# A change to a kernel

A Trainium2 kernel in Tile. Each change is traced through the code before it is run; then its result is given, and at the end why.

## The inputs

From the reference program:

~~~python
D_MODEL = 1024
BATCH = 1
SEQ = 256
DEPTH = 2
GRID_W = 64
CTX_LEN = 256
BRANCH_W = 512
N_BRANCH = 3
ATT_HEADS = 4
ATT_DH = 64
ATT_DV = 2 * ATT_DH
ATT_QK = ATT_HEADS * 2 * ATT_DH
Q_BLOCK = 128
ROPE_BASE = 10000.0
LRU_BLOCKS = 8
LRU_BS = BRANCH_W // LRU_BLOCKS
LRU_C = 8.0
CONV_W = 4
SSD_HEADDIM = 64
SSD_HEADS = BRANCH_W // SSD_HEADDIM
SSD_GROUPS = 2
SSD_HPG = SSD_HEADS // SSD_GROUPS
SSD_STATE = 128
SSD_CHUNK = 128
SSD_XBC = BRANCH_W + 2 * SSD_GROUPS * SSD_STATE
N_DIR = 2
N_EXPERTS = 64
TOP_K = 8
N_GROUPS = 8
TOPK_GROUPS = 4
EXPERT_F = 256
SHARED_F = 256
ROUTED_SCALE = 2.5
MOE_BLOCK = 128
DN_ALPHA = (2 * DEPTH) ** 0.25
DN_BETA = (8 * DEPTH) ** -0.25
LN_EPS = 1e-5
RMS_EPS = 1e-6
IN_WIDTHS = (ATT_QK, ATT_QK, ATT_HEADS * ATT_DV,
             BRANCH_W, BRANCH_W,
             BRANCH_W, SSD_XBC, N_DIR * SSD_HEADS,
             N_BRANCH * D_MODEL)
IN_SPLITS = tuple(int(s) for s in np.cumsum(IN_WIDTHS)[:-1])
IN_TOTAL = int(sum(IN_WIDTHS))
~~~

The reference program's inputs, by name, type and shape:

~~~text
x: float32 [1, 256, 1024]
c: float32 [1, 1024]
ctx: float32 [1, 256, 1024]
c_ctx: float32 [1024]
w_mod: float32 [2, 1024, 6144]
b_mod: float32 [2, 6144]
w_in: float32 [2, 1024, 7184]
lam_q: float32 [2, 2, 64]
lam_k: float32 [2, 2, 64]
attn_norm_g: float32 [2, 4, 128]
lru_conv_w: float32 [2, 4, 512]
lru_conv_b: float32 [2, 512]
lru_wa: float32 [2, 2, 8, 64, 64]
lru_ba: float32 [2, 2, 512]
lru_wi: float32 [2, 2, 8, 64, 64]
lru_bi: float32 [2, 2, 512]
lru_lambda: float32 [2, 2, 512]
ssd_conv_w: float32 [2, 4, 1024]
ssd_conv_b: float32 [2, 1024]
ssd_dt_bias: float32 [2, 2, 8]
ssd_a_log: float32 [2, 2, 8]
ssd_d: float32 [2, 8]
ssd_norm_g: float32 [2, 512]
w_branch: float32 [2, 3, 512, 1024]
w_out: float32 [2, 1024, 1024]
ln1_g: float32 [2, 1024]
ln1_b: float32 [2, 1024]
w_router: float32 [2, 1024, 64]
router_bias: float32 [2, 64]
w_up: float32 [2, 64, 1024, 512]
w_down: float32 [2, 64, 256, 1024]
ws_up: float32 [2, 1024, 512]
ws_down: float32 [2, 256, 1024]
ln2_g: float32 [2, 1024]
ln2_b: float32 [2, 1024]
~~~

## The kernel

This version passes the check below. Parts that the changes do not touch are left out, as marked.

~~~python
import math
from contextlib import ExitStack
import concourse.bass as bass
import concourse.tile as tile
from concourse import mybir
from concourse._compat import with_exitstack
from concourse.masks import make_identity
F32 = mybir.dt.float32
F32R = mybir.dt.float32r
I32 = mybir.dt.int32
AF = mybir.ActivationFunctionType
OP = mybir.AluOpType
AX = mybir.AxisListType
DEBUG = False
STOP = ""
P = 128
D = 1024
KD = D // P
SEQ = 256
CTX = 256
T = SEQ + CTX
DEPTH = 2
NE = 64
TOPK = 8
ALPHA = (2 * DEPTH) ** 0.25
LN_EPS = 1e-5
RMS_EPS = 1e-6
ROUTED = 2.5
C_Q, C_K, C_V, C_LX, C_LG, C_Z, C_XBC, C_DT, C_G = 0, 512, 1024, 1536, 2048, 2560, 3072, 4096, 4112
BIG = 1.0e30
SLOTS = {n: i for i, n in enumerate(
    ("H0", "H1", "L0", "L1", "WR0", "WR1", "WH0", "WH1", "WL0", "WL1", "WM", "XA", "XB", "U",
     "Q", "K", "V", "YD", "M0", "M1"))}
SWAP = {0: 14, 1: 15, 2: 16, 3: 17, 14: 0, 15: 1, 16: 2, 17: 3}
FIXED = 3
OVER = (0, -1)
CAPS = (((11, 128), (19, 104), (27, 88), (35, 80), (42, 72)), ((7, 128), (14, 96)))
EXTRA = ({}, {3: 64})
STEP_US = (2.3, 2.0)
def row_bc(ap, n, offset=0):
    return bass.AP(tensor=ap.tensor, offset=ap.offset + offset, ap=[[0, P], [1, n]])
def fold(ap, shape):
    if len(shape) == 2:
        return ap.rearrange("p (a b) -> p a b", a=shape[0])
    if len(shape) == 3:
        return ap.rearrange("p (a b c) -> p a b c", a=shape[0], b=shape[1])
    return ap
class Cells:
    def __init__(self, pool, name, n, size):
        self.pool, self.name, self.size, self.cur = pool, name, size, [None] * n
    def get(self, i, dt):
        if self.cur[i] is None or self.cur[i][1] is not dt:
            name = f"{self.name}{i}"
            self.cur[i] = (self.pool.tile([P, self.size], dt, name=name, tag=name), dt)
        return self.cur[i][0]
    def __getitem__(self, i):
        if isinstance(i, slice):
            return [self.get(j, F32) for j in range(i.start, i.stop)]
        return self.get(i, F32)
class Side:
    def __init__(self):
        self.q, self.credit, self.step = [], 0.0, 2.3
        self.slow, self.slow_credit, self.slow_step = None, 0.0, 9.0
    def add(self, g):
        self.q.append(g)
        return g
    def one(self):
        g = self.q.pop(0)
        try:
            next(g)
        except StopIteration:
            return
        self.q.append(g)
    def pump(self, us):
        self.slow_credit += us
        if self.slow is not None and self.slow_credit >= self.slow_step:
            self.slow_credit -= self.slow_step
            if next(self.slow, 0) == 0:
                self.slow = None
        self.credit += us
        while self.credit >= self.step:
            self.credit -= self.step
            if self.q:
                self.one()
    def need(self, *gens):
        while any(g in self.q for g in gens):
            for g in gens:
                if g in self.q:
                    try:
                        next(g)
                    except StopIteration:
                        self.q.remove(g)
    def finish(self):
        while self.slow is not None:
            if next(self.slow, 0) == 0:
                self.slow = None
            if self.q:
                self.one()
        while self.q:
            self.one()
@with_exitstack
def tile_kernel(ctx: ExitStack, tc: tile.TileContext, A: dict, out: bass.AP):
    nc = tc.nc
    V, S, G, PE, SP = nc.vector, nc.scalar, nc.gpsimd, nc.tensor, nc.sync
    def ddump(name, shape):
        return nc.dram_tensor("dbg_" + name, shape, F32, kind="ExternalOutput").ap() if DEBUG else None
    dram = ctx.enter_context(tc.tile_pool(name="dram", bufs=1, space=bass.MemoryType.DRAM))
    big = ctx.enter_context(tc.tile_pool(name="big", bufs=1))
    cp = ctx.enter_context(tc.tile_pool(name="cp", bufs=1))
    wk = ctx.enter_context(tc.tile_pool(name="wk", bufs=2))
    ps = ctx.enter_context(tc.tile_pool(name="ps", bufs=1, space=bass.MemoryType.PSUM))
    slots = Cells(big, "s", len(SLOTS), 2048)
    tt = Cells(big, "t", 13, 512)
    tms = [big.tile([P, 512], F32, name=f"tm{i}") for i in range(3)]
    banks = {"mm": [ps.tile([P, 512], F32, name=f"mm{i}") for i in range(2)],
             "sd": [ps.tile([P, 512], F32, name=f"sd{i}") for i in range(4)],
             "tr": [ps.tile([P, 512], F32, name=f"tr{i}") for i in range(2)]}
    turn = {"mm": 0, "sd": 0, "tr": 0, "tm": 0}
    def bank(k):
        b = banks[k][turn[k] % len(banks[k])]
        turn[k] += 1
        return b
    def tmp():
        turn["tm"] += 1
        return tms[turn["tm"] % 3]
    def view(t, off, shape):
        n = 1
        for s in shape:
            n *= s
        return fold(t[:, off:off + n], shape)
    def slot(l, name, shape, dt=F32, off=0):
        i = SLOTS[name]
        return view(slots.get(SWAP.get(i, i) if l else i, dt), off, shape)
    ident = cp.tile([P, P], F32, name="ident")
    make_identity(nc, ident)
    ones = cp.tile([P, P], F32, name="ones")
    V.memset(ones, 1.0)
    col_i = cp.tile([P, 256], F32, name="col_i")
    G.iota(col_i, pattern=[[1, 256]], base=0, channel_multiplier=0, allow_small_or_imprecise_dtypes=True)
    row_i = cp.tile([P, 1], F32, name="row_i")
    G.iota(row_i, pattern=[[0, 1]], base=0, channel_multiplier=1, allow_small_or_imprecise_dtypes=True)
    m_le, m_ge, m_gt, m_lt = [cp.tile([P, P], F32, name=f"mask{i}") for i in range(4)]
    for m, op in ((m_le, OP.is_ge), (m_ge, OP.is_le), (m_gt, OP.is_lt), (m_lt, OP.is_gt)):
        V.tensor_scalar(m, col_i[:, :P], row_i, None, op0=op)
    rowtok = cp.tile([P, 4], F32, name="rowtok")
    G.iota(rowtok, pattern=[[P, 4]], base=1, channel_multiplier=1, allow_small_or_imprecise_dtypes=True)
    tri8 = cp.tile([P, 8, 8], F32, name="tri8")
    G.iota(tri8, pattern=[[-1, 8], [1, 8]], base=0, channel_multiplier=0, allow_small_or_imprecise_dtypes=True)
    V.tensor_scalar(tri8, tri8, 0.0, None, op0=OP.is_lt)
    mhalf = cp.tile([P, 2], F32, name="mhalf")
    V.memset(mhalf, -0.5)
    pick = cp.tile([P, 16], F32, name="pick")
    V.tensor_reduce(pick, ident.rearrange("p (j m) -> p m j", m=32)[:, 0:16, :], axis=AX.X, op=OP.add)
    def rsqrt_small(o, i, scale, eps, n):
        V.tensor_scalar(o, i, scale, eps, op0=OP.mult, op1=OP.add)
        G.tensor_tensor(o, o, mhalf[:, :n], op=OP.pow)
    def row_loads(srcs, tile_, eng):
        o = 0
        for a in srcs:
            eng.dma_start(tile_[o:o + a.shape[0], :], a)
            o += a.shape[0]
        return o
    def turn_rows(rows, n, name):
        p = bank("tr")
        PE.transpose(p[:, :n], rows[:n, :], ident[:n, :n])
        t = cp.tile([P, n], F32, name=name)
        V.tensor_copy(t, p[:, :n])
        return t
# ... lines 169 to 171 left out
        V.tensor_tensor(e, e, i, op=OP.min)
        S.activation(e, e, AF.Exp)
        V.tensor_scalar(w, e, 2.0, None, op0=OP.add)
# ... lines 175 to 182 left out
        V.scalar_tensor_tensor(o, i, 0.0, e, op0=OP.max, op1=OP.add)
# ... lines 184 to 186 left out
    modc = [cp.tile([P, 48, 2], F32, name=f"modc{l}") for l in range(DEPTH)]
# ... lines 188 to 190 left out
    sT = cp.tile([P, KD, 32], F32, name="sT")
    V.memset(sT, 0.0)
    def mod_load(lc, w):
        l, c = lc
        SP.dma_start(w, A["w_mod"][l, :, c * 256:(c + 1) * 256].rearrange("(k p) f -> p k f", p=P))
    def mod_rows(w):
        p = bank("tr")
        for k in range(KD):
            j = k % 4
            PE.matmul(p[32 * j:32 * j + 32, :256], sT[:, k, :], w[:, k, :], start=k < 4, stop=k >= 4,
                      tile_position=(0, 32 * j))
        rows = wk.tile([P, 256], F32, name="mrows", tag="ra")
        S.activation(rows, p[:, :256], AF.Copy)
        return rows
    def mod_cols(lc, rows):
        l, c = lc
        p = bank("tr")
        for j in range(2):
            PE.matmul(p[:, 2 * j:2 * j + 2], rows[:, j * P:(j + 1) * P], pick[:, 0:2], start=True, stop=True)
        V.scalar_tensor_tensor(modc[l][:, 2 * c:2 * c + 2, :], p[:, :4].rearrange("p (j s) -> p j s", s=2),
                               1.0 if c // 4 in (1, 4) else 0.0,
                               bm[l][:, 2 * c:2 * c + 2, None].to_broadcast([P, 2, 2]), op0=OP.add, op1=OP.add)
# ... lines 213 to 227 left out
    def mod_row(dst, l, which, s):
        for h in range(2):
            p = bank("tr")
            for k in range(4):
                PE.transpose(p[:, k * P:(k + 1) * P],
                             modc[l][:, which * 8 + h * 4 + k, s:s + 1].to_broadcast([P, P]), ident)
            S.activation(dst[:, h * 512:(h + 1) * 512], p, AF.Copy)
            yield
# ... lines 236 to 250 left out
    sg0 = wk.tile([P, 16], F32, name="sg0", bufs=1)
# ... lines 252 to 255 left out
    rope = cp.tile([P, 2, 64], F32, name="rope")
    nsin = cp.tile([P, 2, 32], F32, name="nsin")
    LP = [None, None]
    def params(l, eng):
        q = {}
        rows = wk.tile([P, P], F32, name="rows", bufs=1)
# ... lines 262 to 277 left out
        sm = cp.tile([P, 40], F32, name=f"sm{l}")
# ... lines 279 to 282 left out
        lqm = wk.tile([P, 2], F32, name="ls", bufs=1)
# ... lines 284 to 308 left out
        spt = wk.tile([P, 32], F32, name="spt", bufs=1)
        neg = spt[:, 24:32]
        V.tensor_scalar(neg, pc[:, 36:44], -1.0, None, op0=OP.mult)
        nl = cp.tile([P, 2, 8], F32, name=f"nl{l}")
# ... lines 313 to 319 left out
        nlam = cp.tile([P, 1], F32, name=f"nlam{l}")
# ... lines 321 to 326 left out
    def hT_views(l):
        hi = [slot(l, n, (4, T), F32R) for n in ("H0", "H1")]
        lo = [slot(l, n, (4, T), F32R) for n in ("L0", "L1")]
        return lambda s, k: (hi, lo)[s][k // 4][:, k % 4, :]
    side = Side()
    state = {}
    dt = cp.tile([P, 4, 16], F32, name="dt")
    av = cp.tile([P, 4, 16], F32, name="av")
    dec = cp.tile([P, 4, 6, 8], F32, name="dec")
    class Main:
        def __init__(self, l, cols):
            self.l, self.cols, self.hl, self.raw, self.nl, self.ns = l, cols, {}, {}, 0, 0
        def load(self, upto):
            while self.nl < min(upto + 1, len(self.cols)):
                i = self.nl
                w = slot(self.l, f"WR{i % 2}", (KD, 256))
                c0 = self.cols[i]
                SP.dma_start(w, A["w_in"][self.l, :, c0:c0 + 256].rearrange("(k p) f -> p k f", p=P))
                self.raw[i] = w
                self.nl += 1
        def split(self, upto):
            while self.ns < min(upto + 1, len(self.cols)):
                i = self.ns
                w = self.raw.pop(i)
                hi = slot(self.l, f"WH{i % 2}", (KD, 256), F32R)
                lo = slot(self.l, f"WL{i % 2}", (KD, 256), F32R)
                for k in (0, 4):
                    S.activation(hi[:, k:k + 4, :], w[:, k:k + 4, :], AF.Copy)
                    V.tensor_sub(lo[:, k:k + 4, :], w[:, k:k + 4, :], hi[:, k:k + 4, :].bitcast(F32))
                self.hl[i] = (hi, lo)
                self.ns += 1
                self.load(self.ns + 1)
        def start(self):
            self.load(1)
        def next(self, i):
            self.split(i + 1)
            return self.hl.pop(i)
    def mixer(l, main, order, hT, pre, late):
        last = l == DEPTH - 1
        prm = LP[l]
        nb = 2 if last else 4
        TL = nb * P
        dts = view(tt[11], 0, (4, 16))
        masks = ((m_le, m_gt), (m_ge, m_lt))
        xA, xB = slot(l, "XA", (4, T)), slot(l, "XB", (4, T))
        u = slot(l, "U", (4, T))
        qT, kT, vt = slot(l, "Q", (4, TL)), slot(l, "K", (4, T)), slot(l, "V", (4, 512))
        yd = slot(l, "YD", (nb, 512))
        mgs = [slot(l, n, (4, TL)) for n in ("M0", "M1")]
        mg = lambda j: mgs[j // 4][:, j % 4, :]
        ya, yb, yc = [slot(l, n, (4, TL)) for n in ("XA", "U", "XB")]
        bd = slot(l, "M1", (2, 2, 256), off=1024)
        for i, nm in enumerate(("lru_wa", "lru_wi")):
            for d in range(2):
                src = A[nm][l, d].rearrange("(c two) k j -> two k c j", two=2)
                for h in range(2):
                    SP.dma_start(bd[h * 64:(h + 1) * 64, i, d, :].rearrange("p (c j) -> p c j", c=4), src[h])
        def xt(n):
            return xA[:, n, :] if n < 4 else xB[:, n - 4, :]
        def feat(w, j, n, p=None):
            p = bank("mm")
            c = slice(j * P, (j + 1) * P)
            for k in range(KD):
                PE.matmul(p[:, :n], w[0][:, k, c], hT(0, k)[:, :n], start=k == 0, stop=False)
                PE.matmul(p[:, :n], w[0][:, k, c], hT(1, k)[:, :n], start=False, stop=False)
                PE.matmul(p[:, :n], w[1][:, k, c], hT(0, k)[:, :n], start=False, stop=k == KD - 1)
            return p
        def tok(w, b, n=256):
            p = bank("mm")
            c = slice(b * P, (b + 1) * P)
            for k in range(KD):
                PE.matmul(p[:, :n], hT(0, k)[:, c], w[0][:, k, :n], start=k == 0, stop=False)
                PE.matmul(p[:, :n], hT(0, k)[:, c], w[1][:, k, :n], start=False, stop=False)
                PE.matmul(p[:, :n], hT(1, k)[:, c], w[0][:, k, :n], start=False, stop=k == KD - 1)
            return p
        def conv(o, p, cw, cb, n):
            S.activation(o, p, AF.Identity, bias=cb[:, n:n + 1], scale=cw[:, 2, n:n + 1])
            ov = o.rearrange("p (s t) -> p s t", s=2)
            pv = p.rearrange("p (s t) -> p s t", s=2)
            for j in (0, 1, 3):
                d = j - 2
                lo, hi = max(0, -d), 256 - max(0, d)
                V.scalar_tensor_tensor(ov[:, :, lo:hi], pv[:, :, lo + d:hi + d], cw[:, j, n:n + 1],
                                       ov[:, :, lo:hi], op0=OP.mult, op1=OP.add)
        def h8(ap):
            return ap.rearrange("p (h q) -> p h q", h=8)
        gt = [slot(l, "M0", (4, 512))[:, i, :] for i in range(4)] + [slot(l, "M1", (4, 512))[:, i, :] for i in range(2)]
        def lru_unit(n):
            for d in range(2):
# ... lines 416 to 441 left out
        def lru():
            for n in range(4):
                while n == 2 and "lx" not in state:
                    yield
                yield from lru_unit(n)
# ... lines 447 to 449 left out
        def ssd_block(b):
# ... lines 451 to 463 left out
            bt = wk.tile([P, 256], F32, name="bt", tag="rb", bufs=1)
# ... lines 465 to 505 left out
            for g in range(2):
                for d in range(2):
                    E = ams[2 * g + d]
# ... lines 509 to 520 left out
        def ssd_carry(d, b, s):
            t = tt[10 + d]
            V.tensor_mul(h8(t), h8(s), dec[:, b, 3 * d + 2, :, None].to_broadcast([P, 8, 64]))
            G.tensor_tensor(stt[d][b], stt[d][b], t, op=OP.add)
            return stt[d][b]
        def ssd_off(d, b):
            if b >= nb:
                return
            tk = slice(b * P, (b + 1) * P)
            p = bank("sd")
            for g in range(2):
                PE.matmul(p[:, g * 256:(g + 1) * 256], xt(6 + g)[:, tk], Sin[d][b][:, g * 256:(g + 1) * 256],
                          start=True, stop=True)
            t = tt[10 + d]
            V.tensor_mul(h8(t), h8(p), dec[:, b, 3 * d, :, None].to_broadcast([P, 8, 64]))
            G.tensor_tensor(yd[:, b, :], yd[:, b, :], t, op=OP.add)
# ... lines 537 to 562 left out
        def ssd_norm(b):
            tk = slice(b * P, (b + 1) * P)
            ss = wk.tile([P, 2], F32, name="ss", bufs=5)
# ... lines 566 to 580 left out
        def att_unit(h, b, e):
# ... lines 582 to 584 left out
            nm = wk.tile([P, 2], F32, name="nm", bufs=5)
            dn = wk.tile([P, 2], F32, name="dn", bufs=5)
# ... lines 587 to 612 left out
            ss = wk.tile([P, 1], F32, name="ass", bufs=5)
# ... lines 614 to 622 left out
        def att_worker(w):
            while units or "qkv" not in state:
                if not units:
                    yield
                    continue
                h, b = units.pop(0)
                yield from att_unit(h, b, tt[2 * w:2 * w + 2])
        wb = {}
        def load_wb(i):
            br, jq = divmod(i, 4)
            if i >= 12:
                return
            wb[i] = []
            for h in range(2):
                t = view(tt[9 + 2 * (i % 2) + h], 0, (2, 256))
                br_ = (1, 2, 0)[br]
                SP.dma_start(t, A["w_branch"][l, br_, h * 256:(h + 1) * 256, jq * 256:(jq + 1) * 256]
                             .rearrange("(k p) f -> p k f", p=P))
                wb[i].append(t)
        nw = TL / 512 * 5.2
        state.clear()
        LN = {}
        pend = []
        def flush():
            while pend:
                dst, r = pend.pop(0)
                pt = bank("tr")
                for h in range(2):
                    PE.transpose(pt[:, h * P:(h + 1) * P], r[:, h * P:(h + 1) * P], ident)
                V.tensor_copy(dst, pt[:, :256].rearrange("p (h t) -> p h t", h=2))
        for i, (kind, arg) in enumerate(order):
            w = main.next(i)
            if kind == "lx":
                for j in range(2):
                    n = 2 * arg + j
                    p = feat(w, j, T)
                    conv(u[:, n, :], p, prm["lcw"], prm["lcb"], n)
                    side.pump(5.2)
                if arg == 0:
                    g_lru = side.add(lru())
                else:
                    state["lx"] = 1
            elif kind == "xbc":
                if arg == 0:
                    wd = view(tt[8], 0, (KD, 32))
                    V.memset(wd, 0.0)
                    SP.dma_start(wd[:, :, :16], A["w_in"][l, :, C_DT:C_DT + 16].rearrange("(k p) f -> p k f", p=P))
                for j in range(2):
                    n = 2 * arg + j
                    p = feat(w, j, T)
                    conv(xt(n), p, prm["scw"], prm["scb"], n)
                    sg = tmp()
                    S.activation(sg, xt(n), AF.Sigmoid)
                    G.tensor_tensor(xt(n), xt(n), sg, op=OP.mult)
                    side.pump(5.2)
                if arg == 1:
                    p = bank("sd")
                    for q in range(2):
                        for k in range(KD):
                            c = 32 * (k % 4)
                            PE.matmul(p[c:c + 32, :], wd[:, k, :], hT(q, k).bitcast(F32), start=q == 0 and k < 4,
                                      stop=q == 1 and k >= 4, tile_position=(0, c))
                    S.activation(tt[9], p, AF.Copy)
                if arg == 2:
                    p = bank("sd")
                    for b in range(4):
                        PE.matmul(p[:, b * 16:(b + 1) * 16], tt[9][:, b * P:(b + 1) * P], pick, start=True, stop=True)
                    V.tensor_add(dts, p[:, :64].rearrange("p (b h) -> p b h", b=4),
                                 prm["dtb"][:, None, :].to_broadcast([P, 4, 16]))
                if arg == 3:
                    g_ssd = side.add(ssd())
            elif kind in "qk":
                if late and kind == "k" and arg == 0:
                    side.add(late)
                dst = (qT if kind == "q" else kT)[:, 2 * arg:2 * arg + 2, :]
# ... lines 698 to 713 left out
            elif kind == "v":
                for b in range(4):
                    p = tok(w, b)
                    S.activation(vt[:, b, arg * 256:(arg + 1) * 256], p[:, :256], AF.Copy)
                    flush()
                    side.pump(2.6)
                units += [(2 * arg + h, b) for b in range(nb) for h in range(2)]
                if arg == 1:
                    state["qkv"] = 1
            elif kind == "lg":
                side.need(g_lru)
                for j in range(2):
                    n = 2 * arg + j
                    p = feat(w, j, TL)
                    gl = tmp()
                    S.activation(gl[:, :TL], p[:, :TL], AF.Gelu_apprx_tanh)
                    G.tensor_tensor(yb[:, n, :], yb[:, n, :], gl[:, :TL], op=OP.mult)
                    side.pump(nw)
            elif kind == "z":
                side.need(g_ssd)
                for b in range(nb):
                    p = tok(w, b)[:, :256]
                    c = slice(arg * 256, (arg + 1) * 256)
                    z = tmp()
                    S.activation(z[:, :256], p, AF.Sigmoid)
                    V.tensor_mul(z[:, :256], z[:, :256], p)
                    G.tensor_tensor(yd[:, b, c], yd[:, b, c], z[:, :256], op=OP.mult)
                    if arg == 1:
                        LN.setdefault("norm", []).append(side.add(ssd_norm(b)))
                    side.pump(2.6)
            else:
                br, jq = arg
                ib = 4 * (1, 2, 0).index(br) + jq
                if ib == 0:
# ... lines 748 to 753 left out
                    side.need(*LN["att"])
                    pre()
                load_wb(ib + 1)
                y = (ya, yb, yc)[br]
                for jj in range(2):
                    j = jq * 2 + jj
                    p = feat(w, jj, TL)
                    g = tmp()
                    S.activation(g[:, :TL], p[:, :TL], AF.Sigmoid)
                    p2 = bank("mm")
                    for k in range(4):
                        PE.matmul(p2[:, :TL], wb[ib][k // 2][:, k % 2, jj * P:(jj + 1) * P], y[:, k, :],
                                  start=k == 0, stop=k == 3)
                    if br == 1:
                        V.tensor_mul(mg(j), g[:, :TL], p2[:, :TL])
                    else:
                        V.tensor_mul(g[:, :TL], g[:, :TL], p2[:, :TL])
                        G.tensor_tensor(mg(j), mg(j), g[:, :TL], op=OP.add)
                    side.pump(nw * 1.65)
        side.finish()
        if DEBUG:
            for nm, y in (("ya", ya), ("yb", yb), ("yc", yc)):
                o = ddump(nm + "T" + str(l), [512, TL])
                SP.dma_start(o.rearrange("(n p) t -> p n t", p=P), y)
        return mg
    def normalize(halves, mrow, xres, t):
        for h in range(2):
            c = slice(h * 512, (h + 1) * 512)
            V.tensor_mul(t[:, c], halves[h], mrow[:, c])
        st = wk.tile([P, 2, 6], F32, name="ln_st")
        for h in range(2):
            c = slice(h * 512, (h + 1) * 512)
            V.scalar_tensor_tensor(t[:, c], xres[h], ALPHA, t[:, c], op0=OP.mult, op1=OP.add)
            V.bn_stats(st[:, h, :], t[:, c])
        mv = wk.tile([P, 4], F32, name="ln_mv")
        V.bn_aggr(mv[:, 0:2], st.rearrange("p a b -> p (a b)"))
        rsqrt_small(mv[:, 2:3], mv[:, 1:2], 1.0, LN_EPS, 1)
        return mv
    def layer_norm(o, halves, mrow, xres, grow, brow, t):
        mv = normalize(halves, mrow, xres, t)
        V.scalar_tensor_tensor(t, t, mv[:, 0:1], grow, op0=OP.subtract, op1=OP.mult)
        V.scalar_tensor_tensor(o, t, mv[:, 2:3], brow, op0=OP.mult, op1=OP.add)
    def rows_dma(dst, ap):
        SP.dma_start(dst, row_bc(ap, D))
    def sublayer2(l, mg, R):
        last = l == DEPTH - 1
        nb = 2 if last else 4
        TL = nb * P
        xr = lambda b: slot(l, f"H{b // 2}", (2, D))[:, b % 2, :]
        h2 = [slot(l, ("L0", "L1")[i], (4, TL)) if not last else slot(l, "H1", (4, TL), off=1024 * i) for i in range(2)]
        h2T = lambda k: h2[k // 4][:, k % 4, :]
        h2d = dram.tile([TL, D], F32, name=f"h2d{l}")
        accs = [] if last else [dram.tile([TL + P, D], F32, name=f"acc{i}") for i in range(2)]
        ring = ["WL0", "Q", "K", "V", "YD", "M0", "M1", "WH0", "WH1", "WR0", "WR1", "WL1"]
        if last:
            ring.insert(1, "L0")
        def load(name, src, shape):
            w = slot(l, name, shape)
            SP.dma_start(w, src.rearrange("(k p) f -> p k f", p=P))
            return w
# ... lines 814 to 817 left out
        valw = view(tt[11], 0, (NE, nb, 2))
        wr = view(tt[8], 0, (KD, NE))
        SP.dma_start(wr, A["w_router"][l].rearrange("(k p) e -> p k e", p=P))
        rb = wk.tile([P, 256], F32, name="rbias", tag="rb", bufs=1)[:, :NE]
# ... lines 822 to 824 left out
        shw = []
        if not last:
            z = tt[2]
            V.memset(z, 0.0)
            for h in range(2):
                c = slice(h * 512, (h + 1) * 512)
                SP.dma_start(accs[1][:, c].rearrange("(b p) d -> p b d", p=P), z[:, None, :].to_broadcast([P, nb + 1, 512]))
                SP.dma_start(accs[0][TL:, c], z)
        hvs = {}
        def w_out(b):
            hv = hvs[b] = []
            for h in range(2):
                SP.dma_start(xres[b % 2][h], xd[b][:, h * 512:(h + 1) * 512])
            for h in range(2):
                p = bank("mm")
                for q in range(2):
                    for k in range(KD):
                        PE.matmul(p[:, q * 256:(q + 1) * 256], mg(k)[:, b * P:(b + 1) * P], R["wo"][2 * h + q][:, k, :],
                                  start=k == 0, stop=k == KD - 1)
                hv.append(p)
        def norm1(b):
            layer_norm(xr(b), hvs.pop(b), R["m2"][b // 2], xres[b % 2], R["g1"], R["b1"], tln[b % 2])
            t = tln[b % 2]
            G.tensor_tensor(t, xr(b), R["m4"][b // 2], op=OP.mult)
            G.tensor_tensor(t, t, R["m3"][b // 2], op=OP.add)
            SP.dma_start(h2d[b * P:(b + 1) * P, :], t)
# ... lines 851 to 864 left out
        def router(b):
            p = bank("tr")
            for k in range(KD):
                PE.matmul(p[:, :NE], h2T(k)[:, b * P:(b + 1) * P], wr[:, k, :], start=k == 0, stop=k == KD - 1)
            S.activation(sc[:, b, :], p[:, :NE], AF.Sigmoid)
        def route(b0):
# ... lines 871 to 878 left out
            gs = wk.tile([P, n, 8], F32, name="gs", bufs=1)
# ... lines 880 to 888 left out
            gm = wk.tile([P, n, 8], F32, name="gm", bufs=1)
# ... lines 890 to 896 left out
            t8 = wk.tile([P, n, 8], F32, name="t8", bufs=1)
# ... lines 898 to 902 left out
        def places(b0):
# ... lines 904 to 910 left out
            wsum = wk.tile([P, n], F32, name="wsum", bufs=1)
# ... lines 912 to 919 left out
        def swiglu_act(p, n=P):
            a = tmp()
            S.activation(a[:n, :256], p[:n, :256], AF.Sigmoid)
            V.tensor_mul(a[:n, :256], a[:n, :256], p[:n, :256])
            V.tensor_mul(a[:n, :256], a[:n, :256], p[:n, 256:])
            return a
        def act_T(a, kind, n=P):
            p = bank(kind)
            for j in range(2):
                PE.transpose(p[:, j * P:j * P + n], a[:n, j * P:(j + 1) * P], ident[:n, :n])
            return p
        def shared_up(b):
            p = acc_ps[2 + b] if last else bank("sd")
            for k in range(KD):
                PE.matmul(p, h2T(k)[:, b * P:(b + 1) * P], shw[k // 4][:, k % 4, :], start=k == 0, stop=k == KD - 1)
            return swiglu_act(p)
        def shared_down(b, a):
            p = act_T(a, "tr")
            S.activation(a[:, 256:], p[:, :256], AF.Copy)
            aT = a[:, 256:].rearrange("p (k n) -> p k n", k=2)
            for h in range(2):
                p = acc_ps[2 * b + h] if last else bank("sd")
                for k in range(2):
                    PE.matmul(p, aT[:, k, :], shw[2][:, k, h * 512:(h + 1) * 512], start=k == 0, stop=k == 1 and not last)
                if not last:
                    y = tt[6 + h]
                    S.activation(y, p, AF.Copy)
                    SP.dma_start(accs[0][b * P:(b + 1) * P, h * 512:(h + 1) * 512], y)
# ... lines 948 to 966 left out
        NUN = len(units)
# ... lines 968 to 997 left out
        def used():
            i = pos[1]
            pos[1] += 1
            done.update(c for c in stages[i] if until[c] == i)
            fill()
# ... lines 1003 to 1108 left out
        trash = cp.tile([P, 1], F32, name=f"trash{l}")
# ... lines 1110 to 1117 left out
        def halves(t):
            R = units[t][2]
            return [(r, slice(R * i, R * i + R), (0, R * i) if len(units[t][0]) > 1 else None) for i, r in enumerate(units[t][0])]
        def select(t, n, mms):
# ... lines 1122 to 1125 left out
            tr_ = wk.tile([P, 1], F32, name="ixt", bufs=2)
            si = wk.tile([P, 1], I32, name="si", bufs=8)
            wc = wk.tile([P, 1], F32, name="wc", bufs=8)
# ... lines 1129 to 1132 left out
            if len(mms) > 1 and not last:
# ... lines 1134 to 1137 left out
                si2 = wk.tile([P, 1], I32, name="si2", bufs=4)
# ... lines 1139 to 1141 left out
            if last:
                tk = wk.tile([P, 1], F32, name="tkc", bufs=8)
                V.tensor_scalar(tk[:n], p[:n, 0:1], -1.0, None, op0=OP.add)
                toks[t] = tk
        def gather(t, X, n):
            G.indirect_dma_start(out=X[:n, :], out_offset=None, in_=h2d[:, :],
                                 in_offset=bass.IndirectOffsetOnAxis(ap=idx[t][0][:n, :1], axis=0),
                                 bounds_check=TL - 1, oob_is_err=False)
        def one_hot(t):
            OH = view(tt[(8, 6)[t % 2]], 0, (nb, P))
            rk, base, R = units[t]
            if len(rk) > 1:
                V.tensor_tensor(OH.rearrange("p b (i n) -> p b i n", i=2),
                                col_i[:, None, None, :R].to_broadcast([P, nb, 2, R]),
                                posm[:, rk[0]:rk[0] + 2, :].rearrange("p i b -> p b i")[:, :, :, None]
                                .to_broadcast([P, nb, 2, R]), op=OP.is_equal)
            else:
                V.tensor_tensor(OH[:, :, :R], col_i[:, None, base:base + R].to_broadcast([P, nb, R]),
                                posm[:, rk[0], :, None].to_broadcast([P, nb, R]), op=OP.is_equal)
            return OH
        def pick_tokens(t, OH):
            select(t, rows(t), [(rs, OH, valw[:, r], tp) for r, rs, tp in halves(t)])
            gather(t, Xb[t % len(Xb)], rows(t))
        XT = lambda t, h: view(tt[2 * (t % 2) + h], 0, (4, P))
        def turn_x(t, h):
            X, n = Xb[t % len(Xb)], rows(t)
            p = bank("tr")
            for k in range(4):
                PE.transpose(p[:, k * P:k * P + n], X[:n, (4 * h + k) * P:(4 * h + k + 1) * P], ident[:n, :n])
            pv = p.rearrange("p (k n) -> p k n", k=4)[:, :, :n]
            if h:
                V.tensor_copy(XT(t, h)[:, :, :n], pv)
            else:
                S.activation(XT(t, h)[:, :, :n], pv, AF.Copy)
        def up(t, p):
            for k in range(KD):
                for r, rs, tp in halves(t):
                    PE.matmul(p[rs, :], XT(t, k // 4)[:, k % 4, rs], W[r, k // 4][:, k % 4, :], start=k == 0,
                              stop=k == KD - 1, tile_position=tp)
            used()
        def turn_a(t):
            a, n = acts[t], rows(t)
            p = act_T(a, "tr" if last else "sd", n)
            acts[t] = fold(a[:, 256:], (2, P))
            S.activation(acts[t][:, :, :n], fold(p[:, :256], (2, P))[:, :, :n], AF.Copy)
        def down(t, h, p):
            a = acts[t]
            for k in range(2):
                for r, rs, tp in halves(t):
                    PE.matmul(p[rs, :], a[:, k, rs], W[r, 2][:, k, h * 512:(h + 1) * 512], start=k == 0, stop=k == 1,
                              tile_position=tp)
            if h:
                used()
        turn["acc"] = 0
        def scatter(y, si, rs):
            G.indirect_dma_start(out=accs[turn["acc"] % 2][:, :],
                                 out_offset=bass.IndirectOffsetOnAxis(ap=si[:rs.stop - rs.start, :1], axis=0),
                                 in_=y[rs, :], in_offset=None, bounds_check=TL + P - 1, oob_is_err=True, compute_op=OP.add)
            turn["acc"] += 1
# ... lines 1201 to 1214 left out
        def down_split(t):
            wc, n = wcs.pop(t), rows(t)
            for h in range(2):
                c = slice(h * 512, (h + 1) * 512)
                p = bank("mm")
                down(t, h, p)
                S.activation(ysp[0][:n, c], p[:n, :], AF.Copy, scale=wc[:n])
                V.scalar_tensor_tensor(ysp[1][:n, c], p[:n, :], wc[:n], ysp[0][:n, c].bitcast(F32), op0=OP.mult,
                                       op1=OP.subtract)
            acts.pop(t)
        def spread(t):
            s = wk.tile([P, 256], F32R, name="sprd", tag="rb", bufs=1)
            n = rows(t)
            V.tensor_scalar(s[:n], col_i[:n], toks.pop(t)[:n], None, op0=OP.is_equal)
            return s
        def combine(t, s, stop=False):
            n = rows(t)
            for b in range(2):
                for h in range(2):
                    c = slice(h * 512, (h + 1) * 512)
                    for q in range(2):
                        PE.matmul(acc_ps[2 * b + h], s[:n, b * P:(b + 1) * P], ysp[q][:n, c], start=False,
                                  stop=stop and q == 1)
        def overflow(t):
            live = {ring[chunks.index(c) % len(ring)] for c in W if c not in done}
            spare = [n for n in ring if n not in live]
            X1, y = [Xb[(NUN + i) % len(Xb)] for i in range(2)]
            nu = nc.values_load(eui[0:1, 2 * nu_max:2 * nu_max + 1], min_val=0, max_val=nu_max)
            with tc.For_i(0, nu) as i:
                r = nc.values_load(eui[0:1, bass.ds(i, 1)], min_val=0, max_val=NE - 1)
                e = nc.values_load(eui[0:1, bass.ds(i + nu_max, 1)], min_val=0, max_val=NE - 1)
                wu = [slot(l, n, (4, 512)) for n in spare[:2]]
                wd = slot(l, spare[2], (2, D))
                for h in range(2):
                    SP.dma_start(wu[h], A["w_up"][l, bass.ds(e, 1), h * 512:(h + 1) * 512, :]
                                 .rearrange("o (k p) f -> p (o k) f", p=P))
                SP.dma_start(wd, A["w_down"][l, bass.ds(e, 1)].rearrange("o (k p) f -> p (o k) f", p=P))
                pcol = wk.tile([P, nb, 1], F32, name="pcol", bufs=1)
                V.tensor_copy(pcol, posm[:, bass.ds(r, 1), :].rearrange("p o b -> p b o"))
                bse = wk.tile([P, 1], F32, name="bse", bufs=1)
                V.tensor_copy(bse, eu[:, bass.ds(i, 1)])
                V.tensor_scalar(pcol, pcol, bse, None, op0=OP.subtract)
                vw = wk.tile([P, nb, 2], F32, name="vw", bufs=1)
                V.tensor_copy(vw, valw[:, bass.ds(r, 1), :, :].rearrange("p o b c -> p (o b) c"))
                OH = view(tt[8], 0, (nb, P))
                V.tensor_tensor(OH, col_i[:, None, :P].to_broadcast([P, nb, P]), pcol.to_broadcast([P, nb, P]),
                                op=OP.is_equal)
                select(NUN, P, [(slice(0, P), OH, vw, None)])
                gather(NUN, X1, P)
                xt_ = [XT(t, h) for h in range(2)]
                for h in range(2):
                    p = bank("tr")
                    for k in range(4):
                        PE.transpose(p[:, k * P:(k + 1) * P], X1[:, (4 * h + k) * P:(4 * h + k + 1) * P], ident)
                    S.activation(xt_[h], p.rearrange("p (k n) -> p k n", k=4), AF.Copy)
                p = bank("mm")
                for k in range(KD):
                    PE.matmul(p, xt_[k // 4][:, k % 4, :], wu[k // 4][:, k % 4, :], start=k == 0, stop=k == KD - 1)
                a = swiglu_act(p)
                p = act_T(a, "tr")
                S.activation(a[:, 256:], p[:, :256], AF.Copy)
                aT = fold(a[:, 256:], (2, P))
                if last:
                    sv = tt[9][:, :256]
                    V.tensor_scalar(sv, col_i, toks[NUN], None, op0=OP.is_equal)
                for h in range(2):
                    c = slice(h * 512, (h + 1) * 512)
                    p = bank("mm")
                    for k in range(2):
                        PE.matmul(p, aT[:, k, :], wd[:, k, c], start=k == 0, stop=k == 1)
                    S.activation(y[:, c], p, AF.Copy, scale=wcs[NUN])
                    if last:
                        for b in range(2):
                            PE.matmul(acc_ps[2 * b + h], sv[:, b * P:(b + 1) * P], y[:, c], start=False, stop=False)
                if not last:
                    G.indirect_dma_start(out=accs[0][:, :],
                                         out_offset=bass.IndirectOffsetOnAxis(ap=idx[NUN][0][:, :1], axis=0),
                                         in_=y, in_offset=None, bounds_check=TL + P - 1, oob_is_err=True,
                                         compute_op=OP.add)
        PF = len(Xb) - 1
# ... lines 1295 to 1304 left out
        for t in range(NUN + 1):
            OH = None
# ... lines 1307 to 1313 left out
            if t + PF < NUN:
                OH = one_hot(t + PF)
            if t < NUN:
                p = bank("mm")
                up(t, p)
                acts[t] = swiglu_act(p, rows(t))
            if not last:
                if t:
                    down_scatter(t - 1)
                else:
                    used()
                if t + 1 < NUN:
                    turn_x(t + 1, 0)
                    turn_x(t + 1, 1)
                if OH is not None:
                    pick_tokens(t + PF, OH)
                if t < NUN:
                    turn_a(t)
            else:
                if t + 1 < NUN:
                    turn_x(t + 1, 0)
                if t and t < NUN:
                    combine(t - 1, s)
                if t < NUN:
                    turn_a(t)
                if OH is not None:
                    pick_tokens(t + PF, OH)
            if t == OVER[l] + NUN:
                overflow(t)
            if t == 4:
                overflow_tables()
            if t == 10:
                fin = fin_rows(l)
            if fin and t > 10 and t % 2:
                next(fin, None)
        if last:
            combine(NUN - 1, s, True)
        return xr, accs, acc_ps
    FR = {}
    def fin_rows(l):
        last = l == DEPTH - 1
# ... lines 1355 to 1378 left out
            def rows():
                for s in range(nst):
                    yield from mod_row(m2[s], l, 2, s)
            side.add(rows())
        return go
    def late_rows(l):
        nst = 1 if l == DEPTH - 1 else 2
        R["m4"] = [slot(l, "WH0", (2, D))[:, i, :] for i in range(nst)]
        R["m3"] = [slot(l, "WH1", (2, D))[:, i, :] for i in range(nst)]
        for s in range(nst):
            for which, dst in ((4, R["m4"][s]), (3, R["m3"][s])):
                for _ in mod_row(dst, l, which, s):
                    pass
    R = {}
    CO = {"lx": (C_LX, 256), "xbc": (C_XBC, 256), "q": (C_Q, 256), "k": (C_K, 256), "v": (C_V, 256),
# ... lines 1394 to 1400 left out
    mains = [Main(l, cols) for l in range(DEPTH)]
# ... lines 1402 to 1404 left out
    hT = hT_views(0)
    xb, xf = [None] * KD, [None] * KD
    def x_turn(k):
        xb[k] = bank("sd")
        for b in range(4):
            PE.transpose(xb[k][:, b * P:(b + 1) * P], x0[b][:, k * P:(k + 1) * P], ident)
    def x_mod(k):
        f = xf[k] = tmp()
        S.activation(f[:, :SEQ], xb[k][:, :SEQ], AF.Identity, bias=modc[0][:, k, 0:1], scale=modc[0][:, 8 + k, 0:1])
        V.tensor_scalar(f[:, SEQ:], xb[k][:, SEQ:], modc[0][:, 8 + k, 1:2], modc[0][:, k, 1:2], op0=OP.mult, op1=OP.add)
    def x_split(k):
        S.activation(hT(0, k), xf[k], AF.Copy)
        V.tensor_sub(hT(1, k), xf[k], hT(0, k).bitcast(F32))
# ... lines 1418 to 1437 left out
    for l in range(DEPTH):
        last = l == DEPTH - 1
        nb = 2 if last else 4
        side.step = STEP_US[l]
        mg = mixer(l, mains[l], order, hT, before_merge(l), pg1 if l == 0 else None)
        if STOP == f"mix{l}":
            return
        late_rows(l)
        if not last:
            mul, add = modc[1][:, 8:16, :], modc[1][:, 0:8, :]
            t = view(tt[12], 0, (KD, 2))
            V.tensor_mul(t, mul, LP[1]["lb"][:, :, None].to_broadcast([P, KD, 2]))
            V.tensor_add(add, add, t)
            V.tensor_mul(mul, mul, LP[1]["lg"][:, :, None].to_broadcast([P, KD, 2]))
        xr, accs, acc_ps = sublayer2(l, mg, R)
        if STOP == f"moe{l}":
# ... lines 1454 to 1457 left out
                x_ = xr(b)
                layer_norm(x_, acc_ps[2 * b:2 * b + 2], FR["m5"][0], [x_[:, :512], x_[:, 512:]], FR["g2"], FR["b2"], tln[b])
                SP.dma_start(out.rearrange("o (b p) d -> p (o b) d", p=P)[:, b, :], x_)
            continue
        xsd = dram.tile([SEQ, D], F32, name="xsd")
        hT = hT_views(1)
        a01 = [[slot(l, n, (2, D))[:, i, :] for i in range(2)] for n in ("U", "WM", "M0", "M1")]
        for b in range(nb):
            for i in range(2):
                SP.dma_start(a01[b][i], accs[i][b * P:(b + 1) * P, :])
            if b == 1:
                mains[1].start()
        def norm_rows(b):
            a, x_ = a01[b], xr(b)
            G.tensor_tensor(a[0], a[0], a[1], op=OP.add)
            mv = normalize([a[0][:, :512], a[0][:, 512:]], FR["m5"][b // 2], [x_[:, :512], x_[:, 512:]], a[0])
            V.tensor_scalar(x_, a[0], mv[:, 0:1], mv[:, 2:3], op0=OP.subtract, op1=OP.mult)
        def norm_turn(b):
            x_, s = xr(b), b // 2
            for h in range(2):
                p = bank("tr")
                for k in range(4):
                    PE.transpose(p[:, k * P:(k + 1) * P], x_[:, (4 * h + k) * P:(4 * h + k + 1) * P], ident)
                f = tmp()
                for k in range(4):
                    kk = 4 * h + k
                    S.activation(f[:, k * P:(k + 1) * P], p[:, k * P:(k + 1) * P], AF.Identity,
                                 bias=modc[1][:, kk, s:s + 1], scale=modc[1][:, 8 + kk, s:s + 1])
                fv = f.rearrange("p (k n) -> p k n", k=4)
                tk = slice(b * P, (b + 1) * P)
                hi = slot(1, f"H{h}", (4, T), F32R)[:, :, tk]
                lo = slot(1, f"L{h}", (4, T), F32R)[:, :, tk]
                S.activation(hi, fv, AF.Copy)
                (G if h == 0 else V).tensor_tensor(lo, fv, hi.bitcast(F32), op=OP.subtract)
        for b in range(nb + 1):
            if b < nb:
                norm_rows(b)
            if b == 3:
                mains[1].split(0)
            if b:
                norm_turn(b - 1)
        for b in range(2):
            x_ = xr(b)
            G.tensor_tensor(x_, x_, FR["g2"], op=OP.mult)
            G.tensor_tensor(x_, x_, FR["b2"], op=OP.add)
            SP.dma_start(xsd[b * P:(b + 1) * P, :], x_)
        xd = [xsd[b * P:(b + 1) * P, :] for b in range(2)]
_INS = ["x", "c", "ctx", "c_ctx", "w_mod", "b_mod", "w_in", "lam_q", "lam_k", "attn_norm_g",
# ... lines 1506 to 1509 left out
_OUTS = [((1, SEQ, D), "float32")]
def _rope_table():
    import numpy as np
    t = np.arange(SEQ)
    inv = (10000.0 ** (-np.arange(16, dtype=np.float32) / np.float32(16))).astype(np.float32)
    ang = np.concatenate([(t // 64).astype(np.float32)[:, None] * inv,
                          (t % 64).astype(np.float32)[:, None] * inv], axis=-1)
    return np.concatenate([np.cos(ang), np.sin(ang)], axis=-1).astype(np.float32)
def kernel(**inputs):
# ... lines 1519 to 1525 left out
    for name in _INS + ["c_rope"]:
        a = _rope_table() if name == "c_rope" else _np.ascontiguousarray(inputs[name])
        arrays[f"in_{name}_dram"] = a
        A[name] = nc.dram_tensor(f"in_{name}_dram", a.shape, _mybir.dt.from_np(a.dtype), kind="ExternalInput").ap()
    shape, dtype = _OUTS[0]
    out = nc.dram_tensor("out_0_dram", shape, _mybir.dt.from_np(_np.dtype(dtype)), kind="ExternalOutput").ap()
# ... lines 1532 to 1536 left out
~~~

## The check

Each version is built for the chip and then run in the instruction-level simulator with its race detector on. The run must end, and the outputs must be finite and agree with the reference within bounds. A version can fail by a data race, a semaphore race, a deadlock, NaN or inf, wrong values, a read of memory that it has not written, or a refusal by the build. The simulator fills memory that was never written with NaN and refuses most reads of bytes that still belong to an earlier tile. Tile gives a tile its slot at its first write; tiles of one tag take their slots in the order in which the code first writes them, while other ready work may be reordered; a deadlock over slots is found when the kernel is built.

## Change 1, to the kernel above

~~~diff
--- before.py
+++ after.py
@@ -31,7 +31,7 @@
 SLOTS = {n: i for i, n in enumerate(
     ("H0", "H1", "L0", "L1", "WR0", "WR1", "WH0", "WH1", "WL0", "WL1", "WM", "XA", "XB", "U",
      "Q", "K", "V", "YD", "M0", "M1"))}
-SWAP = {0: 14, 1: 15, 2: 16, 3: 17, 14: 0, 15: 1, 16: 2, 17: 3}
+SWAP = {0: 14, 1: 15, 2: 16, 3: 17, 4: 18, 5: 19, 14: 0, 15: 1, 16: 2, 17: 3, 18: 4, 19: 5}
 FIXED = 3
 OVER = (0, -1)
 CAPS = (((11, 128), (19, 104), (27, 88), (35, 80), (42, 72)), ((7, 128), (14, 96)))
@@ -361,6 +361,13 @@
         def next(self, i):
             self.split(i + 1)
             return self.hl.pop(i)
+    def feat(hT, w, j, t0, t1, p):
+        c = slice(j * P, (j + 1) * P)
+        for k in range(KD):
+            PE.matmul(p[:, t0:t1], w[0][:, k, c], hT(0, k)[:, t0:t1], start=k == 0, stop=False)
+            PE.matmul(p[:, t0:t1], w[0][:, k, c], hT(1, k)[:, t0:t1], start=False, stop=False)
+            PE.matmul(p[:, t0:t1], w[1][:, k, c], hT(0, k)[:, t0:t1], start=False, stop=k == KD - 1)
+        return p
     def mixer(l, main, order, hT, pre, late):
         last = l == DEPTH - 1
         prm = LP[l]
@@ -383,14 +390,6 @@
                     SP.dma_start(bd[h * 64:(h + 1) * 64, i, d, :].rearrange("p (c j) -> p c j", c=4), src[h])
         def xt(n):
             return xA[:, n, :] if n < 4 else xB[:, n - 4, :]
-        def feat(w, j, n, p=None):
-            p = bank("mm")
-            c = slice(j * P, (j + 1) * P)
-            for k in range(KD):
-                PE.matmul(p[:, :n], w[0][:, k, c], hT(0, k)[:, :n], start=k == 0, stop=False)
-                PE.matmul(p[:, :n], w[0][:, k, c], hT(1, k)[:, :n], start=False, stop=False)
-                PE.matmul(p[:, :n], w[1][:, k, c], hT(0, k)[:, :n], start=False, stop=k == KD - 1)
-            return p
         def tok(w, b, n=256):
             p = bank("mm")
             c = slice(b * P, (b + 1) * P)
@@ -640,7 +639,8 @@
                              .rearrange("(k p) f -> p k f", p=P))
                 wb[i].append(t)
         nw = TL / 512 * 5.2
-        state.clear()
+        state.pop("lx", 0)
+        state.pop("qkv", 0)
         LN = {}
         pend = []
         def flush():
@@ -655,7 +655,7 @@
             if kind == "lx":
                 for j in range(2):
                     n = 2 * arg + j
-                    p = feat(w, j, T)
+                    p = feat(hT, w, j, 0, T, bank("mm"))
                     conv(u[:, n, :], p, prm["lcw"], prm["lcb"], n)
                     side.pump(5.2)
                 if arg == 0:
@@ -669,7 +669,8 @@
                     SP.dma_start(wd[:, :, :16], A["w_in"][l, :, C_DT:C_DT + 16].rearrange("(k p) f -> p k f", p=P))
                 for j in range(2):
                     n = 2 * arg + j
-                    p = feat(w, j, T)
+                    begun = state.pop((arg, j), None)
+                    p = feat(hT, w, j, SEQ, T, begun) if begun else feat(hT, w, j, 0, T, bank("mm"))
                     conv(xt(n), p, prm["scw"], prm["scb"], n)
                     sg = tmp()
                     S.activation(sg, xt(n), AF.Sigmoid)
@@ -724,7 +725,7 @@
                 side.need(g_lru)
                 for j in range(2):
                     n = 2 * arg + j
-                    p = feat(w, j, TL)
+                    p = feat(hT, w, j, 0, TL, bank("mm"))
                     gl = tmp()
                     S.activation(gl[:, :TL], p[:, :TL], AF.Gelu_apprx_tanh)
                     G.tensor_tensor(yb[:, n, :], yb[:, n, :], gl[:, :TL], op=OP.mult)
@@ -757,7 +758,7 @@
                 y = (ya, yb, yc)[br]
                 for jj in range(2):
                     j = jq * 2 + jj
-                    p = feat(w, jj, TL)
+                    p = feat(hT, w, jj, 0, TL, bank("mm"))
                     g = tmp()
                     S.activation(g[:, :TL], p[:, :TL], AF.Sigmoid)
                     p2 = bank("mm")
@@ -804,7 +805,7 @@
         h2T = lambda k: h2[k // 4][:, k % 4, :]
         h2d = dram.tile([TL, D], F32, name=f"h2d{l}")
         accs = [] if last else [dram.tile([TL + P, D], F32, name=f"acc{i}") for i in range(2)]
-        ring = ["WL0", "Q", "K", "V", "YD", "M0", "M1", "WH0", "WH1", "WR0", "WR1", "WL1"]
+        ring = ["WL0", "Q", "K", "V", "YD", "M0", "M1", "WH0", "WH1", "WL1", "WR0", "WR1"]
         if last:
             ring.insert(1, "L0")
         def load(name, src, shape):
@@ -1338,6 +1339,9 @@
                     turn_a(t)
                 if OH is not None:
                     pick_tokens(t + PF, OH)
+            if t == NUN and not last:
+                mains[1].start()
+                mains[1].split(1)
             if t == OVER[l] + NUN:
                 overflow(t)
             if t == 4:
@@ -1461,15 +1465,13 @@
             continue
         xsd = dram.tile([SEQ, D], F32, name="xsd")
         hT = hT_views(1)
-        a01 = [[slot(l, n, (2, D))[:, i, :] for i in range(2)] for n in ("U", "WM", "M0", "M1")]
+        a01 = [[slot(l, n, (2, D))[:, i, :] for i in range(2)] for n in ("U", "WM", "WR0", "WR1")]
         for b in range(nb):
             for i in range(2):
                 SP.dma_start(a01[b][i], accs[i][b * P:(b + 1) * P, :])
-            if b == 1:
-                mains[1].start()
         def norm_rows(b):
             a, x_ = a01[b], xr(b)
-            G.tensor_tensor(a[0], a[0], a[1], op=OP.add)
+            (G if b else V).tensor_tensor(a[0], a[0], a[1], op=OP.add)
             mv = normalize([a[0][:, :512], a[0][:, 512:]], FR["m5"][b // 2], [x_[:, :512], x_[:, 512:]], a[0])
             V.tensor_scalar(x_, a[0], mv[:, 0:1], mv[:, 2:3], op0=OP.subtract, op1=OP.mult)
         def norm_turn(b):
@@ -1488,14 +1490,16 @@
                 hi = slot(1, f"H{h}", (4, T), F32R)[:, :, tk]
                 lo = slot(1, f"L{h}", (4, T), F32R)[:, :, tk]
                 S.activation(hi, fv, AF.Copy)
-                (G if h == 0 else V).tensor_tensor(lo, fv, hi.bitcast(F32), op=OP.subtract)
+                V.tensor_sub(lo, fv, hi.bitcast(F32))
         for b in range(nb + 1):
             if b < nb:
                 norm_rows(b)
-            if b == 3:
-                mains[1].split(0)
             if b:
                 norm_turn(b - 1)
+            if b == 2:
+                for i in range(2):
+                    for j in range(2):
+                        state[i, j] = feat(hT, mains[1].hl[i], j, 0, SEQ, bank("sd"))
         for b in range(2):
             x_ = xr(b)
             G.tensor_tensor(x_, x_, FR["g2"], op=OP.mult)
~~~

### Trace

1. The diff, in order.
- SWAP: for layer 1, WR0/WR1 (4, 5) go to cells 18, 19, and M0/M1 go to 4, 5.
- `feat` moves out of `mixer` and takes `hT`, a column range and a bank.
- `state.clear()` becomes two pops, so keys `(i, j)` survive.
- lx, lg and gate calls of `feat` pass `bank("mm")`. The xbc calls may finish a `begun` bank over columns 256:512.
- `ring`: WL1 moves from last place to before WR0. The first entries stay WL0, Q, K.
- In the layer 0 expert loop, at `t == NUN`, `mains[1].start()` and `mains[1].split(1)` are added, in front of the `overflow(t)` test.
- `a01` uses WR0/WR1 instead of M0/M1, and the late `start()` goes.
- `norm_rows(0)` adds on Vector, and `norm_turn` subtracts on Vector.
- `split(0)` at b == 3 goes. At b == 2 four `feat` calls fill the four `sd` banks.

2. Swap arithmetic. SLOTS numbers WR0=4, WR1=5, WH0=6, WH1=7, WL0=8, WL1=9, Q=14, K=15, M0=18, M1=19. Layer 1 raw weights land in cells 18 and 19. Layer 0's `a01[2]`, `a01[3]` are cells 4 and 5. Do they meet? They are distinct cells, and layer 1's `M0`, `M1`, `bd` and `gt` resolve to 4 and 5 after `a01` has been consumed. All are F32, so the Cells object hands back the same tile and access tracking orders them. This closes.

3. `start()` at t == NUN: `load(1)` writes cells 18 and 19 by DMA, with `nl` = 2. Layer 0's ring used M0/M1 in F32 as well. Their expert readers are issued by then, because `down_scatter(NUN - 1)` precedes this hunk. The write waits for those readers as a tracked WAR on the same tile.

4. `split(1)` by hand.
- First trip, i = 0: it pops raw 0, takes `hi = slot(1, "WH0", ..., F32R)` in cell 6 and `lo = slot(1, "WL0", ..., F32R)` in cell 8, then `load(2)` refills cell 18.
- Second trip, i = 1: cells 7 and 9 become F32R, and `load(3)` refills cell 19.
- `hl[0]` and `hl[1]` keep these tiles. Cells 6 to 9 are not in SWAP, so layer 0 and layer 1 share them.
- Which dtype was there? `load` in `sublayer2` takes `slot(l, name, shape)`, F32. So `get` makes a new F32R tile under tag `s8` in pool `big`, whose `bufs=1`. Its predecessor's expert reads are earlier in program order, so this first replacement can proceed.

5. Who asks for cell 8 next? `OVER = (0, -1)`, so for l = 0 `t == OVER[l] + NUN` is true at the very same t = NUN, directly after the split. `overflow` begins with `live = {ring[...] for c in W if c not in done}` and `spare = [n for n in ring if n not in live]`. It then takes `wu = [slot(l, n, (4, 512)) for n in spare[:2]]` and `wd = slot(l, spare[2], (2, D))`. Is WL0 in `spare`?

6. Counting `used()`: t = 0 gives one from `up` and one from the `else` branch. Each t from 1 to NUN-1 gives one from `up` and one from `down` at h = 1. t = NUN gives the last from `down`. That is 2·NUN + 1 calls, and by then the last unit's weights have passed their last use. `done.update(... until[c] == i)` retires the chunks whose last stage is the one that the `used()` call handles. The bodies of `fill` and `down_scatter` and the construction of `stages` are left out, but at this point no expert unit remains to use a ring weight, so the first entries of `ring` are likely not in `live`. Then `spare[:3]` is WL0, Q, K. `live` looks only at expert chunks and does not know of `mains[1].hl`.

7. What does `slot(0, "WL0", (4, 512))` return? `get(8, F32)` finds `cur[8][1]` is F32R, so `self.cur[i][1] is not dt` holds and a new tile, F32, is made under tag `s8`. Its first write is `SP.dma_start(wu[h], A["w_up"]...)` inside `For_i`. With one buffer, it needs the F32R `lo` tile released.

8. When is that `lo` tile released? It is read after the overflow: `state[i, j] = feat(hT, mains[1].hl[i], ...)` at b == 2 uses `w[1]` with i = 0, and mixer 1 reads it again through `main.next(0)`. A release waits for all accessors of a tile. Could the scheduler run those readers ahead of the loop? `feat` reads `hT(0, k)`, written by `norm_turn` from `xr(b)`, which comes from `norm_rows`. That one reads `a01[b][i]`, loaded by DMA from `accs`. The overflow loop itself writes `accs[0]` by `G.indirect_dma_start(out=accs[0][:, :], ...)`, so those loads wait for the loop. The chain is: loop DMA into s8 → release of `lo` → `feat` → hT → `norm_rows` → load of `accs[0]` → the loop's scatter → `wu[0]` written. This is a cycle. It does not depend on the runtime trip count `nu`, because the tile writes are traced at build.

9. Would it instead be a stale read by `feat`? No: `lo` is a held tile object with later accessors, so its slot is not handed over before they run. Before the change `split(0)` came at b == 3, after the overflow, so the F32 tile's accessors were all earlier. Moving the split is what inverts the order.

10. Q and K (cells 14, 15) in the overflow: layer 1's H0/H1 in F32R replace them in `norm_turn`, after the overflow. They add no cycle.

11. Begun banks. The first pass writes columns 0:256 of four `sd` tiles, and the second writes 256:512 with `start=k == 0`. The Trainium skill's PSUM page says a first-flag matmul clears has_written bits across the bank but not data, so the completed left half stays. At b == 2, `norm_turn(0)` and `norm_turn(1)` have supplied tokens 0:256. `order` and the side work in `lru_unit` are partly left out, so whether another `sd` user intervenes is not settled here.

12. Engine moves: `V.tensor_tensor` on SBUF F32 and `V.tensor_sub` into F32R use the same operand kinds as `split`'s `V.tensor_sub`. `state.pop` keeps tuple keys, which layer 0 never has. Both are harmless.

13. Weighing. Steps 5 to 8 give a slot cycle on tag `s8`, certain on every schedule once WL0 is spare, and it is met while the kernel is built. The `sd` question is only possible and would come later. The expected end is a deadlock over slots at build, with the unprinted stage bookkeeping as the one uncertainty.

Verdict before the run: it deadlocks (chance of passing: 7 in 100).

### Result

The version deadlocked.

~~~text
DeadlockException: Deadlock detected!
Tile s8_8109 (needed by I-8069, BassTileLoopBlock from kernel.py::1244) is waiting for a slot of tag 's8' (without tag= or offset=, a tile's tag is its name) of pool 'big' (bufs=1); all of that tag's slots are held by s8_8042.
If the tiles on a line above must be live at the same time, raise bufs= for their tag or give some of them another tag.
  line 1536, in kernel: with _tile.TileContext(nc) as tc, tc.manual_schedule():
~~~

## Trying a fix

Steps 5 to 8 found this fault: the message's s8_8109 is overflow's F32 WL0 tile, whose loop needs the single s8 slot, and s8_8042 is the F32R low half. The repair must put overflow's tile first; moving only split(1) keeps the early start().

~~~diff
--- before.py
+++ after.py
@@ -1342,7 +1342,8 @@
             if t == NUN and not last:
                 mains[1].start()
-                mains[1].split(1)
             if t == OVER[l] + NUN:
                 overflow(t)
+            if t == NUN and not last:
+                mains[1].split(1)
             if t == 4:
                 overflow_tables()
~~~

The F32 tile in cell 8 is now finished inside overflow before the F32R tile takes the slot, and feat reads only the later tile. The early start() writes cells 18 and 19, which the likely spare set WL0, Q, K leaves alone. Both splits still precede the feat calls at b == 2. The remaining risk is a hidden second fault in the held sd banks or in left-out users of the swapped cells, judged smaller than the chance of a clean run. Chance of passing: 84 in 100.

The patched version passed the check.

The run confirms that the slot deadlock on tag `s8` is gone and that no other fault shows in the check; the patched version was not run on a chip. The patch cures the fault. It gives up issuing both splits, and the raw loads 2 and 3 that they start, ahead of the overflow loop. Another place is `spare` in `overflow`, which could leave out the cells that `mains[1].hl` holds; it means that putting overflow's tile first is one repair and not, as the try said, one that must be made. The early `start()` stays in the patched version. The forecast's spare set guessed at left-out stage code.

## Why change 1 failed

The rule comes from the message's `bufs=1` and from `get`: a cell asked for in another dtype makes a new tile under the same tag, and with one slot that tile's first write waits for the last use of the tile before it. If that last use depends on the block that needs the new tile, no order exists. In the starting kernel `split(0)` ran at `b == 3`, after `overflow`, so the F32 tile was finished before the F32R tile took the slot.

On a chip. The build stops while the instructions are being ordered, so no program exists and nothing reaches a chip.

The trace in hindsight. The forecast before the run was right. Steps 5 to 8 decided it, and the cycle they trace holds. The recount agrees: WL0 is cell 8, `load(2)` and `load(3)` refill cells 18 and 19, and the calls of `used()` come to 2·NUN + 1, provided that `down_scatter`, whose body is left out, calls `down` once for each half. Step 6 judged `live` with `stages` and `fill` left out; the message settles the part that matters, since the loop did ask for `s8`. Step 11 left open whether another user of `sd` comes between the two halves of a begun bank. The patched version has the same code there and passed the check, so the checker found no fault in it.

To carry over. When a prefetch for the next layer is moved ahead of a block that picks free buffers by name, check that the block's list of live buffers includes the prefetched ones. With `bufs=1` and a cell that makes a new tile on a dtype change, follow whether the held tile's last reader depends on that block.
